# A change to a kernel

A Trainium2 kernel in raw Bass. Each change is traced through the code before it is run; then its result is given, and at the end why.

## The inputs

From the reference program:

~~~python
D_MODEL = 1024
BATCH = 1
SEQ = 256
DEPTH = 1
CHUNK = 64
Q_BLOCK = 128
DSA_HEADS = 8
DSA_HEAD_DIM = D_MODEL // DSA_HEADS
IDX_HEADS = 8
IDX_DIM = 64
IDX_TOPK_MAX = 256
GLA_HEADS = 4
GLA_DK = D_MODEL // 2 // GLA_HEADS
GLA_DV = D_MODEL // GLA_HEADS
GATE_RANK = 16
GATE_TAU = 16.0
N_EXPERTS = 32
TOP_K = 4
D_FF = D_MODEL
SWIGLU_LIMIT = 7.0
SWIGLU_ALPHA = 1.702
EXPERT_BLOCK = 128
EPS = 1e-6
IN_SIZES = (DSA_HEADS * DSA_HEAD_DIM, DSA_HEADS * DSA_HEAD_DIM, DSA_HEADS * DSA_HEAD_DIM,
            IDX_HEADS * IDX_DIM, IDX_DIM, IDX_HEADS,
            GLA_HEADS * GLA_DK, GLA_HEADS * GLA_DK, GLA_HEADS * GLA_DV, GLA_HEADS * GLA_DV,
            GATE_RANK, D_MODEL, D_MODEL)
IN_WIDTH = sum(IN_SIZES)
kernel_name = 'hybrid_dsa_gla_moe_adaln_block'
_drawn_inputs = setup_inputs
def setup_inputs(seed: int = 0) -> dict:
    key = jax.random.key(seed)
    ks = jax.random.split(key, 24)
    D = D_MODEL
    def nrm(k, shape, scale):
        return jax.random.normal(k, shape, jnp.float32) * scale
    return {
        'x': nrm(ks[0], (BATCH, SEQ, D), 1.0),
        'c': nrm(ks[1], (BATCH, D), 1.0),
        'w_ada': nrm(ks[2], (DEPTH, D, 6 * D), D ** -0.5),
        'b_ada': nrm(ks[3], (DEPTH, 6 * D), 0.02),
        'norm1_g': 1.0 + nrm(ks[4], (DEPTH, D), 0.02),
        'w_in': nrm(ks[5], (DEPTH, D, IN_WIDTH), D ** -0.5),
        'w_gate_lr': nrm(ks[6], (DEPTH, GATE_RANK, GLA_HEADS * GLA_DK), GATE_RANK ** -0.5),
        'b_gate': nrm(ks[7], (DEPTH, GLA_HEADS * GLA_DK), 0.1),
        'gla_norm_g': 1.0 + nrm(ks[8], (DEPTH, GLA_DV), 0.02),
        'w_branch_a': nrm(ks[9], (DEPTH, DSA_HEADS * DSA_HEAD_DIM, D), (DSA_HEADS * DSA_HEAD_DIM) ** -0.5),
        'w_branch_b': nrm(ks[10], (DEPTH, GLA_HEADS * GLA_DV, D), (GLA_HEADS * GLA_DV) ** -0.5),
        'w_out': nrm(ks[11], (DEPTH, D, D), D ** -0.5),
        'norm2_g': 1.0 + nrm(ks[12], (DEPTH, D), 0.02),
        'router_w': nrm(ks[13], (DEPTH, D, N_EXPERTS), D ** -0.5),
        'router_b': nrm(ks[14], (DEPTH, N_EXPERTS), 0.01),
        'w_gate_up': nrm(ks[15], (DEPTH, N_EXPERTS, D, 2 * D_FF), D ** -0.5),
        'b_gate_up': nrm(ks[16], (DEPTH, N_EXPERTS, 2 * D_FF), 0.02),
        'w_down': nrm(ks[17], (DEPTH, N_EXPERTS, D_FF, D), D_FF ** -0.5),
        'b_down': nrm(ks[18], (DEPTH, N_EXPERTS, D), 0.02),
        'final_g': 1.0 + nrm(ks[19], (D,), 0.02),
    }
def setup_inputs(seed=0):
    import zlib
    import numpy as np
    out = dict(_drawn_inputs(seed))
    spreads = {}
    factors = {'gla_norm_g': 3.889,
     'b_gate_up': 6.732,
     'b_down': 8.0,
     'final_g': 7.897,
     'router_b': 3.764}
    for name, (base, spread) in spreads.items():
        noise = np.random.default_rng([zlib.crc32(name.encode()), seed]).standard_normal(out[name].shape)
        drawn = base * np.exp(spread * noise) if base else spread * noise
        out[name] = __import__('jax').numpy.asarray(drawn.astype(out[name].dtype))
    for name, factor in factors.items():
        out[name] = (out[name] * factor).astype(out[name].dtype)
    return out
~~~

## The kernel

This version passes the check below. Parts that the changes do not touch are left out, as marked.

~~~python
import itertools
import math
from contextlib import ExitStack
import concourse.bass as bass
from concourse import mybir
F32 = mybir.dt.float32
I32 = mybir.dt.int32
BF16 = mybir.dt.bfloat16
ALU = mybir.AluOpType
ACT = mybir.ActivationFunctionType
AX = mybir.AxisListType
ds = bass.ds
P = 128
CHUNK = 64
EPS = 1e-6
IDX_DIM = 64
GATE_TAU = 16.0
TOP_K = 4
LIMIT = 7.0
ALPHA = 1.702
GATE_MOST = LIMIT / (1.0 + math.exp(-ALPHA * LIMIT))
HIDDEN = -1.0e30
GONE = -3.0e38
PAD = -2.0e38
SLOTS = 64
PLAN = (
# ... lines 27 to 44 left out
NUMBER = {name: n for n, (name, _) in enumerate(PLAN)}
TAKER = dict(PLAN)
FIRST = ["ada0", "ada1", "ada2", "colA", "xT0", "xT2", "ada3", "colB", "xT1", "xT3"]
TAKEN = [(name, TAKER[name]) for name in FIRST] + PLAN[10:]
OUT_COUNT = {name: 1 + sum(1 for _, w in TAKEN[:n] if w == who) for n, (name, who) in enumerate(TAKEN)}
PIECES = (
# ... lines 51 to 58 left out
PIECE_NO = {(kind, c): n for n, (kind, c, _) in enumerate(PIECES)}
def hybrid_block(nc, x, c, w_ada, b_ada, norm1_g, w_in, w_gate_lr, b_gate, gla_norm_g, w_branch_a, w_branch_b, w_out,
                 norm2_g, router_w, router_b, w_gate_up, b_gate_up, w_down, b_down, final_g, out):
    _, T, D = x.shape
    TT, KT = T // P, D // P
    H = D // P
    IH = 8
    GH = 4
    DV = D // GH
    NCH = T // CHUNK
    RANK = w_gate_lr.shape[1]
    E = w_gate_up.shape[1]
    MAXB = E + T * TOP_K // SLOTS
# ... lines 72 to 74 left out
    col, at = {}, 0
# ... lines 76 to 78 left out
    def columns(w, a, n):
        return w[0, :, a:a + n].rearrange("(k p) n -> p k n", p=P)
    def piece_source(kind, i):
        w = {"ada": w_ada, "wa": w_branch_a, "wb": w_branch_b, "wo": w_out}.get(kind, w_in)
        return columns(w, col.get(kind, 0) + 512 * i, 512)
    with ExitStack() as ctx:
        KB = 1024
        base = 16512
        def sb(name, at_kb, shape, dt=F32):
            return nc.alloc_sbuf_tensor_at(name, shape, dt, offset=base + int(at_kb * KB))
        def sem(name):
            return ctx.enter_context(nc.semaphore(name))
# ... lines 91 to 93 left out
        bd = sb("bd", 96, [E, D])
        bias3 = sb("bias3", 100, [3 * E, 2 * D], BF16)
        vb = sb("vb", 64, [P, TT, D])
        G = sb("G", 72, [P, GH * T])
# ... lines 98 to 101 left out
        S = [None, sb("S1", 72, [P, GH * DV]), sb("S2", 84, [P, GH * DV]), sb("S3", 92, [P, GH * DV])]
# ... lines 103 to 106 left out
        AT = sb("AT", 96, [P, 512])
        qiT = sb("qiT", 98, [P, IH // 2, T])
        kiT = sb("kiT", 102, [P, T])
        xs = sb("xs", 104, [P, TT, D])
# ... lines 111 to 136 left out
        gt2 = sb("gt2", 180, [P, D])
# ... lines 138 to 143 left out
        fgb = sb("fgb", 190, [P, D])
        ident = sb("ident", 194, [P, P])
# ... lines 146 to 148 left out
        before = sb("before", 195.5, [P, P])
# ... lines 150 to 154 left out
        def small(name, shape, dt=F32):
            n = 1
            for s in shape[1:]:
                n *= s
            t = sb(name, m_at[0], shape, dt)
            m_at[0] += (n * 4 + 31) // 32 * 32 / KB
            assert base + m_at[0] * KB <= 229368
            return t
# ... lines 163 to 176 left out
        sq = small("sq", [P, 8])
        sqe = small("sqe", [P, 8])
        root = small("root", [P, 8])
        rs = small("rs", [P, 8])
        rt_a = small("rt_a", [P, 8])
        rt_b = small("rt_b", [P, 8])
# ... lines 183 to 193 left out
        cumx = sb("cumx", 187.25, [P, E])
        le = sb("le", 187.5, [MAXB + 1, E])
        eofc = sb("eofc", 187.75, [MAXB + 1, 1])
        eofw = sb("eofw", 177, [MAXB + 1, 3 * E])
        first_slot = small("first_slot", [P, TT])
        steps8 = small("steps8", [P, T // SLOTS])
        over = sb("over", 188.25, [P, E, T // SLOTS])
# ... lines 201 to 210 left out
        primer = small("primer", [P, 14])
        usedf = small("usedf", [1, E])
        iota = small("iota", [P, SLOTS])
        warm = small("warm", [P, 2])
        param_rows = sb("param_rows", 144, [4 * KT + GH, P])
        rowt = sb("rowt", 176, [P, TT, 512])
        xg = sb("xg", 128, [P, 4, P])
        gx = sb("gx", 130, [P, 512])
        gcl = sb("gcl", 132, [P, 512])
        sig = sb("sig", 134, [P, 512])
        ucl = sb("ucl", 136, [P, 512])
        act_t = sb("act_t", 138, [P, 512])
        actT = sb("actT", 140, [P, 4, P])
        ysb = sb("ysb", 142, [P, 512])
        sel = sb("sel", 144, [P, TT, SLOTS])
        selw = sb("selw", 144.5, [P, TT, 2, SLOTS])
        selwT = sb("selwT", 145.5, [P, T])
        wT = sb("wT", 147, [E, T])
        esel = sb("esel", 148, [3 * E, SLOTS], BF16)
        final = sb("final", 0, [P, TT, D])
        junk2 = sb("junk2", 132, [P, D])
        bank = [ctx.enter_context(nc.psum_tensor(f"bank{i}", [P, 512], F32)) for i in range(8)]
        sum_bank = [[bank[6], bank[7]], [bank[4], bank[5]]]
        tile_full = sem("tile_full")
        out_act = sem("out_act")
        out_dve = sem("out_dve")
# ... lines 237 to 239 left out
        g2_in, fg_in, brow_in = sem("g2_in"), sem("fg_in"), sem("brow_in")
        modq_ready = sem("modq_ready")
        pool_step, dve_step, act_step = sem("pool_step"), sem("dve_step"), sem("act_step")
# ... lines 243 to 251 left out
        merged_ready, x2_ready, x2ss_ready, x2var_ready, x2root_ready, h2_ready = (
            sem(n) for n in ("merged_ready", "x2_ready", "x2ss_ready", "x2var_ready", "x2root_ready", "h2_ready"))
# ... lines 254 to 256 left out
        gu_in = [sem(f"gu_in{j}") for j in range(8)]
        dn_in = [sem(f"dn_in{j}") for j in range(4)]
        bgu_in, bd_in = sem("bgu_in"), sem("bd_in")
        gu_used = [sem(f"gu_used{j}") for j in range(8)]
        dn_used = [sem(f"dn_used{j}") for j in range(3)]
        bias3_ready = sem("bias3_ready")
        row_scaled, row_added = [sem(f"row_scaled{q}") for q in range(2)], sem("row_added")
        sel_ready, gath_full, gx_out, gxT_full, xg_out = (
            sem(n) for n in ("sel_ready", "gath_full", "gx_out", "gxT_full", "xg_out"))
        selw_ready, selwT_full, selw_out = sem("selw_ready"), sem("selwT_full"), sem("selw_out")
        gu_full, gcl_ready, ucl_ready, sig_ready, gs_ready, act_ready = (
            sem(n) for n in ("gu_full", "gcl_ready", "ucl_ready", "sig_ready", "gs_ready", "act_ready"))
        actT_full, actT_out, y_full, y_out, sc_full, acc_out = (
            sem(n) for n in ("actT_full", "actT_out", "y_full", "y_out", "sc_full", "acc_out"))
        numbers_ready = sem("numbers_ready")
        iota_ready, add_done, last_full = sem("iota_ready"), sem("add_done"), sem("last_full")
        fss_ready, fvar_ready, froot_ready, fin_ready, stored = (
            sem(n) for n in ("fss_ready", "fvar_ready", "froot_ready", "fin_ready", "stored"))
        def tile(name):
            return bank[NUMBER[name] % 8]
        def wait_tile(eng, name):
            eng.wait_ge(tile_full, NUMBER[name] + 1)
# ... lines 279 to 283 left out
        def wait_out(eng, name):
            eng.wait_ge(out_act if TAKER[name] == "A" else out_dve, OUT_COUNT[name])
        class Steps:
            def __init__(self, eng, own):
                self.eng, self.own, self.count, self.last = eng, own, {}, None
            def __call__(self, ins, signal=None):
# ... lines 290 to 292 left out
                self.last = (signal, self.count[signal.name])
            def settle(self):
                self.eng.wait_ge(*self.last)
        block = ctx.enter_context(nc.Block())
        @block.sync
        def _(sp):
            def load_expert_piece(e, j):
                if j < 8:
                    sp.dma_start(gu_slot[j][:], w_gate_up[0, e, j * P:(j + 1) * P, :] if isinstance(e, int) else
                                 w_gate_up[0, ds(e, 1), j * P:(j + 1) * P, :].rearrange("a p n -> p (a n)")).then_inc(gu_in[j], 16)
                else:
                    i = j - 8
                    rows = slice(2 * i * P, 2 * (i + 1) * P)
                    sp.dma_start(dn_slot[i][:].rearrange("p r n -> p (r n)"),
                                 w_down[0, e, rows, :].rearrange("(p r) n -> p (r n)", r=2) if isinstance(e, int) else
                                 w_down[0, ds(e, 1), rows, :].rearrange("a (p r) n -> p (a r n)", r=2)).then_inc(dn_in[i], 16)
            for n, (kind, i, last) in enumerate(PIECES):
                if n >= NP2:
                    wait_read(sp, PIECES[n - NP2][2])
                sp.dma_start(piece[n % NP2][:], piece_source(kind, i)).then_inc(piece_in[n % NP2], 16)
                if n == 3:
                    sp.dma_start(wsm[:, :, 0:96], columns(w_in, col["ki"], 96)).then_inc(wsm_in, 16)
                    sp.dma_start(wsm[:, :, 96:P], columns(w_in, col["lr"], 32)).then_inc(wsm_in, 16)
                if n == 4:
                    sp.dma_start(wgl[:], w_gate_lr[0]).then_inc(wgl_in, 16)
                if n == 7:
                    sp.dma_start(gng[:], gla_norm_g[0:1, :].to_broadcast([P, DV])).then_inc(late_in, 16)
                    sp.dma_start(wr[:], router_w[0].rearrange("(k p) n -> p k n", p=P)).then_inc(late_in, 16)
                    sp.dma_start(rb[:], router_b[0:1, :]).then_inc(late_in, 16)
                if kind in ("wa", "wb"):
                    wait_tile(sp, "o3")
                    load_expert_piece(0, 8 + 2 * (kind == "wb") + i)
            for j in range(8):
                user = [last for n, (_, _, last) in enumerate(PIECES) if n % NP2 == j // 2][-1]
                wait_read(sp, user)
                load_expert_piece(0, j)
            sp.wait_ge(tables_ready, 1)
            with sp.Fori(1, E) as e:
                free = sp.value_load(table_used[0:1, ds(e, 1)], min_val=1, max_val=MAXB + 1)
                for j in range(12):
                    here, used = (gu_in[j], gu_used[j]) if j < 8 else (dn_in[j - 8], (dn_used + [y_full])[j - 8])
                    sp.wait_ge(here, 16 * e)
                    sp.wait_ge(used, free)
                    load_expert_piece(e, j)
            for t in range(TT):
                sp.wait_ge(fin_ready, t + 1)
                sp.dma_start(out[0, t * P:(t + 1) * P, :], final[:, t, :]).then_inc(stored, 16)
            sp.wait_ge(stored, 16 * TT)
        @block.gpsimd
        def _(pool):
            step = Steps(pool, pool_step)
            step(nc.gpsimd.memset(ident[:], 0.0))
            step(nc.gpsimd.memset(ones[:], 1.0))
            step(nc.gpsimd.memset(inv32[:], 1.0 / 32))
            step(nc.gpsimd.memset(stack[:], 0.0))
            step(nc.gpsimd.iota(iota[:], [[1, SLOTS]], base=0, channel_multiplier=0, allow_small_or_imprecise_dtypes=True))
            step.settle()
            step(nc.gpsimd.affine_select(out=ident[:], in_=ident[:], compare_op=ALU.not_equal, fill=1.0, base=0,
                                         pattern=[[-1, P]], channel_multiplier=1))
            for q in range(4):
                v = stack[32 * q:32 * q + 32, :]
                step.settle()
                step(nc.gpsimd.affine_select(out=v, in_=v, compare_op=ALU.not_equal, fill=1.0, base=0,
                                             pattern=[[-1, 32]], channel_multiplier=1))
            step.settle()
            step(nc.gpsimd.affine_select(out=before[:], in_=ones[:], compare_op=ALU.is_gt, fill=0.0, base=0,
                                         pattern=[[1, P]], channel_multiplier=-1))
            step(nc.gpsimd.memset(reset[:], 1.0))
            step.settle()
            step(nc.gpsimd.memset(reset[:].rearrange("p (c i) -> p c i", i=CHUNK)[:, :, 0:1], 0.0), consts_ready)
            wait_out(pool, "AT")
            for half in range(2):
                v = AT[64 * half:64 * half + 64, :].rearrange("p (c i) -> p c i", i=CHUNK)
                step(nc.gpsimd.affine_select(out=v, in_=v, compare_op=ALU.is_ge, fill=0.0, base=0,
                                             pattern=[[0, 2 * GH], [1, CHUNK]], channel_multiplier=-1), at_masked)
            wait_tile(pool, "ya3")
            pool.dma_start(sc2g[:], norm2_g[0:1, :].to_broadcast([P, D])).then_inc(g2_in, 16)
            for part, dst in ((2, gt1), (3, sh2), (5, gt2), (4, fgb)):
                pool.dma_start(dst[:], b_ada[0:1, part * D:(part + 1) * D].to_broadcast([P, D])).then_inc(brow_in, 16)
            wait_tile(pool, "yT3")
            for i in range(3):
                pool.dma_start(bgu[E * i:E * (i + 1), :], b_gate_up[0]).then_inc(bgu_in, 16)
            pool.dma_start(bd[:], b_down[0]).then_inc(bd_in, 16)
            wait_out(pool, "ab5")
            pool.dma_start(fgb[:], final_g.rearrange("(a n) -> a n", a=1).to_broadcast([P, D])).then_inc(fg_in, 16)
            step(nc.gpsimd.iota(steps8[:], [[SLOTS, T // SLOTS]], base=0, channel_multiplier=0,
                                allow_small_or_imprecise_dtypes=True))
            step.settle()
            step(nc.gpsimd.memset(steps8[:, 0:1], -1.0))
            for i in range(3):
                step(nc.gpsimd.iota(expert_no[E * i:E * (i + 1), :], [[0, 1]], base=0, channel_multiplier=1,
                                    allow_small_or_imprecise_dtypes=True))
                step.settle()
            step(nc.gpsimd.iota(number[:], [[0, 1]], base=0, channel_multiplier=1,
                                allow_small_or_imprecise_dtypes=True), numbers_ready)
        @block.scalar
        def _(act):
            step = Steps(act, act_step)
            A = nc.scalar.activation
# ... lines 392 to 394 left out
            act.dma_start(param_rows[4 * KT:4 * KT + GH, :], b_gate[0].rearrange("(h p) -> h p", p=P)).then_inc(param_in, 16)
            act.dma_start(xs[:], x[0].rearrange("(t p) n -> p t n", p=P)).then_inc(x_in, 16)
            def take(name, *ops):
                wait_tile(act, name)
                for n, (o, i, f, kw) in enumerate(ops):
                    ins = A(o, i, f, **kw)
                    if n == len(ops) - 1:
                        step(ins, out_act)
                    else:
                        step(ins)
# ... lines 405 to 435 left out
            def take_qk(dst, kind, i):
                take(f"{kind}{i}", (dst[:, 2 * i:2 * i + 2, :].rearrange("p a b -> p (a b)"), tile(f"{kind}{i}")[:], ACT.Copy, {}))
# ... lines 438 to 511 left out
            def take_sig(dst, kind, i):
                take(f"{kind}{i}", (dst[:, 2 * i:2 * i + 2, :].rearrange("p a b -> p (a b)"), tile(f"{kind}{i}")[:], ACT.Sigmoid, {}))
# ... lines 514 to 536 left out
            def take_partial(t):
                take(f"rp{t}", (rpart[:, t * P:(t + 1) * P], tile(f"rp{t}")[:, 0:P], ACT.Copy, {}))
# ... lines 539 to 552 left out
                act.wait_ge(rneg_ready, t + 1)
                step(A(eexp[:, t, :], lg[:, t, 0:E], ACT.Exp, bias=nr8[:, t:t + 1]), rexp_ready)
            act.wait_ge(gath_full, 1)
            step(A(gx[:], bank[6][:], ACT.Copy), gx_out)
            act.wait_ge(gxT_full, 1)
            step(A(xg[:].rearrange("p j s -> p (j s)"), bank[7][:], ACT.Copy), xg_out)
            take("wt", (wT[:], tile("wt")[0:E, 0:T], ACT.Copy, {}))
            act.wait_ge(tables_ready, 1)
            nb = act.value_load(table_n[0:1, 0:1], min_val=1, max_val=MAXB)
            with act.Fori(0, nb) as g:
                g1_ = act.snap(g + 1)
                g2_ = act.snap(g + 2)
                act.wait_ge(gu_full, g1_)
                A(sig[:], bank[0][:], ACT.Sigmoid, scale=ALPHA).then_inc(sig_ready, 1)
                act.wait_ge(gath_full, g2_)
                A(gx[:], bank[2][:], ACT.Copy).then_inc(gx_out, 1)
                act.wait_ge(actT_full, g1_)
                A(actT[:].rearrange("p c s -> p (c s)"), bank[4][:], ACT.Copy).then_inc(actT_out, 1)
                act.wait_ge(gxT_full, g2_)
                A(xg[:].rearrange("p j s -> p (j s)"), bank[3][:], ACT.Copy).then_inc(xg_out, 1)
                act.wait_ge(selwT_full, g1_)
                A(selwT[:], bank[1][:, 0:T], ACT.Copy).then_inc(selw_out, 1)
                act.wait_ge(y_full, g2_)
                A(ysb[:], bank[5][:], ACT.Copy).then_inc(y_out, 1)
            step(A(warm[:, 0:1], ident[:, 0:1], ACT.Sqrt))
            for t in range(TT):
                act.wait_ge(add_done, t + 1)
                step(A(junk2[:], xs[:, t, :], ACT.Square, accum_out=sq[:, t:t + 1]), fss_ready)
                step.settle()
            act.wait_ge(fvar_ready, 1)
            step(A(root[:, 0:TT], sqe[:, 0:TT], ACT.Sqrt), froot_ready)
        @block.vector
        def _(dve):
            V = nc.vector
            step = Steps(dve, dve_step)
            def chain(ins, signal=None):
                step(ins, signal)
                step.settle()
            def inverse_root(n, count, seen, var_ready, root_ready, first=0):
                c_ = slice(first, first + n)
                dve.wait_ge(*seen)
                chain(V.tensor_scalar(sqe[:, c_], sq[:, c_], 1.0 / count, EPS, ALU.mult, ALU.add), var_ready)
                dve.wait_ge(root_ready, 1 if n > 1 else first + 1)
                chain(V.reciprocal(rt_a[:, c_], root[:, c_]))
                chain(V.tensor_tensor(rt_b[:, c_], rt_a[:, c_], rt_a[:, c_], ALU.mult))
                chain(V.tensor_tensor(rt_b[:, c_], rt_b[:, c_], sqe[:, c_], ALU.mult))
                chain(V.tensor_scalar(rt_b[:, c_], rt_b[:, c_], -0.5, 1.5, ALU.mult, ALU.add))
                chain(V.tensor_tensor(rs[:, c_], rt_a[:, c_], rt_b[:, c_], ALU.mult))
            dve.wait_ge(csig_ready, 1)
            chain(V.tensor_tensor(csig[:], csig[:], ccol, ALU.mult))
            step(V.tensor_copy(silc[:], csig[:].unsqueeze(2).to_broadcast([P, KT, 32])), silc_ready)
# ... lines 604 to 691 left out
            def logits(g):
# ... lines 693 to 699 left out
                L = prob[g % 4][:].rearrange("p (h s) -> p h s", h=n)
# ... lines 701 to 774 left out
            def second_norm(t):
                dve.wait_ge(x2ss_ready, 2 * t + 2)
                chain(V.tensor_tensor(sq[:, t:t + 1], sq[:, t:t + 1], sq[:, TT + t:TT + t + 1], ALU.add))
                inverse_root(1, D, (x2ss_ready, 2 * t + 2), x2var_ready, x2root_ready, first=t)
                for half in range(2):
                    cols_ = slice(512 * half, 512 * half + 512)
                    step(V.scalar_tensor_tensor(h2[:, t, cols_], h2[:, t, cols_], rs[:, t:t + 1], sh2[:, cols_],
                                                ALU.mult, ALU.add), h2_ready)
# ... lines 783 to 829 left out
            second_norm(1)
            for n, s_ in enumerate(gu_used + dn_used + [y_full]):
                step(V.memset(primer[:, n:n + 1], 0.0), s_)
            step(V.memset(primer[:, 13:14], 0.0), acc_out)
            step(V.memset(selwT[:], 0.0), selw_out)
            step(V.memset(ysb[:], 0.0), y_out)
            step(V.memset(lg[:, :, E:E + TOP_K], PAD))
            for t in range(TT):
# ... lines 838 to 883 left out
            def select(e):
                for t in range(TT):
                    ins = V.tensor_scalar(sel[:, t, :], iota[:], slot_id[:, t, ds(e, 1)], None, ALU.is_equal)
                ins.then_inc(sel_ready, 1)
            def select_weights(e, g):
                one = slice(0, 1) if isinstance(e, int) else ds(e, 1)
                V.tensor_scalar(esel[:], ones[0:3 * E, 0:SLOTS], of_block[:, g], None, ALU.mult)
                for t in range(TT):
                    ins = V.tensor_scalar(selw[:, t, :, :], iota[:].unsqueeze(1).to_broadcast([P, 2, SLOTS]),
                                          slot_id[:, t, one], wts[:, t, one], ALU.is_equal, ALU.mult)
                ins.then_inc(selw_ready, 1)
            select_weights(0, slice(0, 1))
            def add_rows(g1_):
                dve.wait_ge(sc_full, g1_)
                for q in range(2):
                    cols_ = slice(512 * q, 512 * q + 512)
                    dve.wait_ge(row_added if q else acc_out, g1_)
                    for t in range(TT):
                        ins = V.tensor_tensor(rowt[:, t, :], sum_bank[t][q][:], gt2[:, cols_], ALU.mult)
                    ins.then_inc(row_scaled[q], 1)
                    dve.wait_ge(row_scaled[q], g1_)
                    for t in range(TT):
                        ins = V.tensor_tensor(xs[:, t, cols_], xs[:, t, cols_], rowt[:, t, :], ALU.add)
                    ins.then_inc(acc_out if q else row_added, 1)
            nb = dve.value_load(table_n[0:1, 0:1], min_val=1, max_val=MAXB)
            with dve.Fori(0, nb) as g:
                g1_ = dve.snap(g + 1)
                e = dve.value_load(table_e[0:1, ds(g + 1, 1)], min_val=0, max_val=E - 1)
                dve.wait_ge(gath_full, g1_)
                dve.wait_ge(selw_ready, g1_)
                V.tensor_scalar(iota[:], iota[:], float(SLOTS), None, ALU.add).then_inc(iota_ready, 1)
                dve.wait_ge(iota_ready, g1_)
                select(e)
                add_rows(g1_)
                dve.wait_ge(gu_full, g1_)
                V.tensor_scalar(ucl[:], bank[1][:], LIMIT + 1.0, 1.0 - LIMIT, ALU.min, ALU.max).then_inc(ucl_ready, 1)
                dve.wait_ge(sig_ready, g1_)
                V.scalar_tensor_tensor(gcl[:], bank[0][:], LIMIT, sig[:], ALU.min, ALU.mult).then_inc(gs_ready, 1)
                dve.wait_ge(gs_ready, g1_)
                V.scalar_tensor_tensor(act_t[:], gcl[:], GATE_MOST, ucl[:], ALU.min, ALU.mult).then_inc(act_ready, 1)
                dve.wait_ge(selwT_full, g1_)
                select_weights(e, ds(g + 1, 1))
            dve.wait_ge(acc_out, dve.snap(nb + 1))
            for t in range(TT):
                dve.wait_ge(last_full, t + 1)
                for q in range(2):
                    ins = V.tensor_tensor(rowt[:, q, :], sum_bank[t][q][:], gt2[:, 512 * q:512 * q + 512], ALU.mult)
                chain(ins)
                chain(V.tensor_tensor(xs[:, t, :], xs[:, t, :], rowt[:].rearrange("p q n -> p (q n)"), ALU.add), add_done)
            inverse_root(TT, D, (fss_ready, TT), fvar_ready, froot_ready)
            dve.wait_ge(fg_in, 16)
            dve.wait_ge(gu_in[0], 16 * E)
            for t in range(TT):
                step(V.scalar_tensor_tensor(final[:, t, :], xs[:, t, :], rs[:, t:t + 1], fgb[:], ALU.mult, ALU.mult), fin_ready)
        @block.tensor
        def _(pe):
            M = nc.tensor.matmul
            filled = [0]
            def begin(name):
                assert PLAN[filled[0]][0] == name, (PLAN[filled[0]][0], name)
                if filled[0] >= 8:
                    wait_out(pe, PLAN[filled[0] - 8][0])
                filled[0] += 1
                return tile(name)
            def full(ins):
                ins.then_inc(tile_full, 1)
# ... lines 950 to 985 left out
            pe.wait_ge(param_in, 64)
            nc.tensor.transpose(bank[7][:, 0:4 * KT + GH], param_rows[:], ident[0:4 * KT + GH, 0:4 * KT + GH]).then_inc(param_full, 1)
            pe.wait_ge(silc_ready, 1)
            def modulation_columns(ps, a, i):
# ... lines 990 to 1190 left out
            for t in range(TT):
                for half in range(2):
                    pe.wait_ge(h2_ready, 2 * t + half + 1)
                    transposes(f"hh{2 * t + half}", h2, t, half)
                ps = begin(f"rp{t}")
# ... lines 1196 to 1211 left out
            full(M(ps[:, 2 * E:3 * E], ones[:], chosen[:, 1, :], start=False, stop=True))
            def gather(into, also=None):
                for t in range(TT):
                    for q in range(2):
                        ins = M(into[64 * q:64 * q + 64, :], sel[:, t, :], h2[:, t, 512 * q:512 * q + 512],
                                start=(t == 0), stop=(t == TT - 1))
                        if also is not None and t == 0 and q == 0:
                            ins.then_inc(also, 1)
                ins.then_inc(gath_full, 1)
            def gather_transposes(into):
                for j in range(4):
                    ins = nc.tensor.transpose(into[:, j * P:(j + 1) * P], gx[:, j * P:(j + 1) * P], ident[:])
                ins.then_inc(gxT_full, 1)
            pe.wait_ge(sel_ready, 1)
            gather(bank[6])
            ps = begin("te")
            pe.wait_ge(eofc_ready, 1)
            full(M(ps[0:3 * E, 0:MAXB + 1], eofw[:], ident[0:MAXB + 1, 0:MAXB + 1], start=True, stop=True))
            pe.wait_ge(gx_out, 1)
            gather_transposes(bank[7])
            ps = begin("wt")
            pe.wait_ge(wts_ready, TT)
            for t in range(TT):
                ins = nc.tensor.transpose(ps[0:E, t * P:(t + 1) * P], wts[:, t, :], ident[:])
            full(ins)
            def scatter():
                for t in range(TT):
                    for q in range(2):
                        ins = M(sum_bank[t][q][:], selwT[64 * q:64 * q + 64, t * P:(t + 1) * P], ysb[64 * q:64 * q + 64, :],
                                start=True, stop=True)
                ins.then_inc(sc_full, 1)
            pe.wait_ge(bias3_ready, 1)
            pe.wait_ge(tables_ready, 1)
            nb = pe.value_load(table_n[0:1, 0:1], min_val=1, max_val=MAXB)
            wait_out(pe, "te")
            wait_out(pe, "wt")
            with pe.Fori(0, nb) as g:
                g1_ = pe.snap(g + 1)
                g2_ = pe.snap(g + 2)
                landed = pe.value_load(table_w[0:1, ds(g, 1)], min_val=16, max_val=16 * E)
                pe.wait_ge(xg_out, g1_)
                pe.wait_ge(selw_ready, g1_)
                pe.wait_ge(selw_out, g1_)
                for k in range(KT):
                    pe.wait_ge(gu_in[k], landed)
                    for u in range(2):
                        for q in range(2):
                            cols_ = slice(1024 * u + 512 * q, 1024 * u + 512 * q + 512)
                            ins = M(bank[u][64 * q:64 * q + 64, :], xg[:, k % 4, 64 * (k // 4):64 * (k // 4) + 64],
                                    gu_slot[k][:, cols_], start=(k == 0), stop=(k == KT - 1))
                    ins.then_inc(gu_used[k] if k < KT - 1 else gu_full, 1)
                    if k == 0:
                        for u in range(2):
                            for q in range(2):
                                cols_ = slice(1024 * u + 512 * q, 1024 * u + 512 * q + 512)
                                M(bank[u][64 * q:64 * q + 64, :], esel[:], bias3[:, cols_], start=False, stop=False)
                        pe.wait_ge(y_out, g1_)
                        scatter()
                pe.wait_ge(sel_ready, g2_)
                gather(bank[2], gu_used[KT - 1])
                pe.wait_ge(ucl_ready, g1_)
                for t in range(TT):
                    ins = nc.tensor.transpose(bank[1][:, t * P:(t + 1) * P], selw[:, t, :, :].rearrange("p a s -> p (a s)"), ident[:])
                ins.then_inc(selwT_full, 1)
                pe.wait_ge(acc_out, g2_)
                pe.wait_ge(act_ready, g1_)
                for j in range(4):
                    ins = nc.tensor.transpose(bank[4][:, j * P:(j + 1) * P], act_t[:].rearrange("p (i m r) -> p i r m", i=2, r=2)[:, j // 2, j % 2, :], ident[:])
                ins.then_inc(actT_full, 1)
                pe.wait_ge(gx_out, g2_)
                gather_transposes(bank[3])
                pe.wait_ge(actT_out, g1_)
                for f in range(KT):
                    if f % 2 == 0:
                        pe.wait_ge(dn_in[f // 2], landed)
                    for q in range(2):
                        ins = M(bank[5][64 * q:64 * q + 64, :], actT[:, f % 4, 64 * (f // 4):64 * (f // 4) + 64],
                                dn_slot[f // 2][:, f % 2, 512 * q:512 * q + 512], start=(f == 0), stop=(f == KT - 1))
                    if f % 2 == 1:
                        ins.then_inc(dn_used[f // 2] if f < KT - 1 else y_full, 1)
            pe.wait_ge(bd_in, 16)
            wait_out(pe, "wt")
            pe.wait_ge(acc_out, pe.snap(nb + 1))
            def bias_rows(t):
                for q in range(2):
                    M(sum_bank[t][q][:], wT[:, t * P:(t + 1) * P], bd[:, 512 * q:512 * q + 512], start=True, stop=False)
            def last_rows(t):
                for q in range(2):
                    ins = M(sum_bank[t][q][:], selwT[64 * q:64 * q + 64, t * P:(t + 1) * P], ysb[64 * q:64 * q + 64, :],
                            start=False, stop=True)
                ins.then_inc(last_full, 1)
            bias_rows(0)
            pe.wait_ge(selw_out, pe.snap(nb + 1))
            pe.wait_ge(y_out, pe.snap(nb + 1))
            last_rows(0)
            bias_rows(1)
            last_rows(1)
_INS = ['x', 'c', 'w_ada', 'b_ada', 'norm1_g', 'w_in', 'w_gate_lr', 'b_gate', 'gla_norm_g', 'w_branch_a', 'w_branch_b',
        'w_out', 'norm2_g', 'router_w', 'router_b', 'w_gate_up', 'b_gate_up', 'w_down', 'b_down', 'final_g']
def kernel(**inputs):
    import numpy as np
    import concourse.bacc as bacc
    from concourse.bass_utils import run_bass_kernel_spmd
    nc = bacc.Bacc("TRN2", target_bir_lowering=False, num_devices=1)
    arrays, args = {}, []
    for name in _INS:
        a = np.ascontiguousarray(inputs[name])
        arrays[f"in_{name}"] = a
        args.append(nc.dram_tensor(f"in_{name}", a.shape, mybir.dt.from_np(a.dtype), kind="ExternalInput").ap())
    out = nc.dram_tensor("out_0", inputs['x'].shape, F32, kind="ExternalOutput").ap()
    hybrid_block(nc, *args, out)
    r = run_bass_kernel_spmd(nc, [arrays], core_ids=[0])
    return r.results[0]["out_0"]
~~~

## The check

Each version is built for the chip and then run in the instruction-level simulator with its race detector on. The run must end, and the outputs must be finite and agree with the reference within bounds. A version can fail by a data race, a semaphore race, a deadlock, NaN or inf, wrong values, a read of memory that it has not written, or a refusal by the build. The simulator fills memory that was never written with NaN and refuses most reads of bytes that still belong to an earlier tile.

## Change 1, to the kernel above

~~~diff
--- before.py
+++ after.py
@@ -194,7 +194,7 @@
         cumx = sb("cumx", 187.25, [P, E])
         le = sb("le", 187.5, [MAXB + 1, E])
         eofc = sb("eofc", 187.75, [MAXB + 1, 1])
-        eofw = sb("eofw", 177, [MAXB + 1, 3 * E])
+        eofw = sb("eofw", 149, [MAXB + 1, 3 * E])
         first_slot = small("first_slot", [P, TT])
         steps8 = small("steps8", [P, T // SLOTS])
         over = sb("over", 188.25, [P, E, T // SLOTS])
@@ -213,7 +213,7 @@
         iota = small("iota", [P, SLOTS])
         warm = small("warm", [P, 2])
         param_rows = sb("param_rows", 144, [4 * KT + GH, P])
-        rowt = sb("rowt", 176, [P, TT, 512])
+        gt2q = sb("gt2q", 176, [P, 512])
         xg = sb("xg", 128, [P, 4, P])
         gx = sb("gx", 130, [P, 512])
         gcl = sb("gcl", 132, [P, 512])
@@ -230,7 +230,9 @@
         final = sb("final", 0, [P, TT, D])
         junk2 = sb("junk2", 132, [P, D])
         bank = [ctx.enter_context(nc.psum_tensor(f"bank{i}", [P, 512], F32)) for i in range(8)]
-        sum_bank = [[bank[6], bank[7]], [bank[4], bank[5]]]
+        sum_bank = [[bank[6], bank[7]], [bank[0], bank[1]]]
+        gu_bank = [bank[4], bank[5]]
+        x_bank, a_bank = bank[2], bank[3]
         tile_full = sem("tile_full")
         out_act = sem("out_act")
         out_dve = sem("out_dve")
@@ -260,18 +262,18 @@
         gu_used = [sem(f"gu_used{j}") for j in range(8)]
         dn_used = [sem(f"dn_used{j}") for j in range(3)]
         bias3_ready = sem("bias3_ready")
-        row_scaled, row_added = [sem(f"row_scaled{q}") for q in range(2)], sem("row_added")
+        gate_ready, final_ready, scaled_act, scaled_dve = (sem(n) for n in ("gate_ready", "final_ready", "scaled_act", "scaled_dve"))
         sel_ready, gath_full, gx_out, gxT_full, xg_out = (
             sem(n) for n in ("sel_ready", "gath_full", "gx_out", "gxT_full", "xg_out"))
         selw_ready, selwT_full, selw_out = sem("selw_ready"), sem("selwT_full"), sem("selw_out")
         gu_full, gcl_ready, ucl_ready, sig_ready, gs_ready, act_ready = (
             sem(n) for n in ("gu_full", "gcl_ready", "ucl_ready", "sig_ready", "gs_ready", "act_ready"))
-        actT_full, actT_out, y_full, y_out, sc_full, acc_out = (
-            sem(n) for n in ("actT_full", "actT_out", "y_full", "y_out", "sc_full", "acc_out"))
+        actT_full, actT_out, y_full, y_out, sc_full = (
+            sem(n) for n in ("actT_full", "actT_out", "y_full", "y_out", "sc_full"))
         numbers_ready = sem("numbers_ready")
         iota_ready, add_done, last_full = sem("iota_ready"), sem("add_done"), sem("last_full")
-        fss_ready, fvar_ready, froot_ready, fin_ready, stored = (
-            sem(n) for n in ("fss_ready", "fvar_ready", "froot_ready", "fin_ready", "stored"))
+        fss_ready, fvar_ready, froot_ready, rs_ready, stored = (
+            sem(n) for n in ("fss_ready", "fvar_ready", "froot_ready", "rs_ready", "stored"))
         def tile(name):
             return bank[NUMBER[name] % 8]
         def wait_tile(eng, name):
@@ -335,9 +337,11 @@
                     sp.wait_ge(used, free)
                     load_expert_piece(e, j)
             for t in range(TT):
-                sp.wait_ge(fin_ready, t + 1)
-                sp.dma_start(out[0, t * P:(t + 1) * P, :], final[:, t, :]).then_inc(stored, 16)
-            sp.wait_ge(stored, 16 * TT)
+                for q, scaled in enumerate((scaled_dve, scaled_act)):
+                    cols_ = slice(512 * q, 512 * q + 512)
+                    sp.wait_ge(scaled, t + 1)
+                    sp.dma_start(out[0, t * P:(t + 1) * P, cols_], final[:, t, cols_]).then_inc(stored, 16)
+            sp.wait_ge(stored, 32 * TT)
         @block.gpsimd
         def _(pool):
             step = Steps(pool, pool_step)
@@ -385,6 +389,20 @@
                 step.settle()
             step(nc.gpsimd.iota(number[:], [[0, 1]], base=0, channel_multiplier=1,
                                 allow_small_or_imprecise_dtypes=True), numbers_ready)
+            wait_out(pool, "ab7")
+            pool.wait_ge(h2_ready, 4)
+            for q in range(2):
+                step.settle()
+                step(nc.gpsimd.tensor_copy(gt2q[64 * q:64 * q + 64, :], gt2[64 * q:64 * q + 64, 512 * q:512 * q + 512]), gate_ready)
+            pool.wait_ge(bd_in, 16)
+            step.settle()
+            step(nc.gpsimd.tensor_tensor(bd[:], bd[:], gt2[0:E, :], ALU.mult), gate_ready)
+            pool.wait_ge(fg_in, 16)
+            pool.wait_ge(gu_in[0], 16 * E)
+            for t in range(TT):
+                pool.wait_ge(add_done, 2 * t + 2)
+                step.settle()
+                step(nc.gpsimd.tensor_tensor(final[:, t, :], xs[:, t, :], fgb[:], ALU.mult), final_ready)
         @block.scalar
         def _(act):
             step = Steps(act, act_step)
@@ -553,9 +571,9 @@
                 act.wait_ge(rneg_ready, t + 1)
                 step(A(eexp[:, t, :], lg[:, t, 0:E], ACT.Exp, bias=nr8[:, t:t + 1]), rexp_ready)
             act.wait_ge(gath_full, 1)
-            step(A(gx[:], bank[6][:], ACT.Copy), gx_out)
+            step(A(gx[:], x_bank[:], ACT.Copy), gx_out)
             act.wait_ge(gxT_full, 1)
-            step(A(xg[:].rearrange("p j s -> p (j s)"), bank[7][:], ACT.Copy), xg_out)
+            step(A(xg[:].rearrange("p j s -> p (j s)"), x_bank[:], ACT.Copy), xg_out)
             take("wt", (wT[:], tile("wt")[0:E, 0:T], ACT.Copy, {}))
             act.wait_ge(tables_ready, 1)
             nb = act.value_load(table_n[0:1, 0:1], min_val=1, max_val=MAXB)
@@ -563,24 +581,29 @@
                 g1_ = act.snap(g + 1)
                 g2_ = act.snap(g + 2)
                 act.wait_ge(gu_full, g1_)
-                A(sig[:], bank[0][:], ACT.Sigmoid, scale=ALPHA).then_inc(sig_ready, 1)
+                A(sig[:], gu_bank[0][:], ACT.Sigmoid, scale=ALPHA).then_inc(sig_ready, 1)
                 act.wait_ge(gath_full, g2_)
-                A(gx[:], bank[2][:], ACT.Copy).then_inc(gx_out, 1)
+                A(gx[:], x_bank[:], ACT.Copy).then_inc(gx_out, 1)
                 act.wait_ge(actT_full, g1_)
-                A(actT[:].rearrange("p c s -> p (c s)"), bank[4][:], ACT.Copy).then_inc(actT_out, 1)
+                A(actT[:].rearrange("p c s -> p (c s)"), a_bank[:], ACT.Copy).then_inc(actT_out, 1)
                 act.wait_ge(gxT_full, g2_)
-                A(xg[:].rearrange("p j s -> p (j s)"), bank[3][:], ACT.Copy).then_inc(xg_out, 1)
+                A(xg[:].rearrange("p j s -> p (j s)"), x_bank[:], ACT.Copy).then_inc(xg_out, 1)
                 act.wait_ge(selwT_full, g1_)
-                A(selwT[:], bank[1][:, 0:T], ACT.Copy).then_inc(selw_out, 1)
-                act.wait_ge(y_full, g2_)
-                A(ysb[:], bank[5][:], ACT.Copy).then_inc(y_out, 1)
+                act.wait_ge(sc_full, g1_)
+                A(selwT[:], gu_bank[1][:, 0:T], ACT.Copy).then_inc(selw_out, 1)
             step(A(warm[:, 0:1], ident[:, 0:1], ACT.Sqrt))
             for t in range(TT):
-                act.wait_ge(add_done, t + 1)
-                step(A(junk2[:], xs[:, t, :], ACT.Square, accum_out=sq[:, t:t + 1]), fss_ready)
-                step.settle()
+                for q in range(2):
+                    act.wait_ge(add_done, 2 * t + q + 1)
+                    step.settle()
+                    step(A(junk2[:, 0:512], xs[:, t, 512 * q:512 * q + 512], ACT.Square, accum_out=sq[:, 2 * q + t:2 * q + t + 1]),
+                         fss_ready)
             act.wait_ge(fvar_ready, 1)
             step(A(root[:, 0:TT], sqe[:, 0:TT], ACT.Sqrt), froot_ready)
+            act.wait_ge(rs_ready, 1)
+            for t in range(TT):
+                act.wait_ge(final_ready, t + 1)
+                step(A(final[:, t, 512:D], final[:, t, 512:D], ACT.Copy, scale=rs[:, t:t + 1]), scaled_act)
         @block.vector
         def _(dve):
             V = nc.vector
@@ -588,7 +611,7 @@
             def chain(ins, signal=None):
                 step(ins, signal)
                 step.settle()
-            def inverse_root(n, count, seen, var_ready, root_ready, first=0):
+            def inverse_root(n, count, seen, var_ready, root_ready, first=0, done=None):
                 c_ = slice(first, first + n)
                 dve.wait_ge(*seen)
                 chain(V.tensor_scalar(sqe[:, c_], sq[:, c_], 1.0 / count, EPS, ALU.mult, ALU.add), var_ready)
@@ -597,7 +620,7 @@
                 chain(V.tensor_tensor(rt_b[:, c_], rt_a[:, c_], rt_a[:, c_], ALU.mult))
                 chain(V.tensor_tensor(rt_b[:, c_], rt_b[:, c_], sqe[:, c_], ALU.mult))
                 chain(V.tensor_scalar(rt_b[:, c_], rt_b[:, c_], -0.5, 1.5, ALU.mult, ALU.add))
-                chain(V.tensor_tensor(rs[:, c_], rt_a[:, c_], rt_b[:, c_], ALU.mult))
+                chain(V.tensor_tensor(rs[:, c_], rt_a[:, c_], rt_b[:, c_], ALU.mult), done)
             dve.wait_ge(csig_ready, 1)
             chain(V.tensor_tensor(csig[:], csig[:], ccol, ALU.mult))
             step(V.tensor_copy(silc[:], csig[:].unsqueeze(2).to_broadcast([P, KT, 32])), silc_ready)
@@ -830,7 +853,6 @@
             second_norm(1)
             for n, s_ in enumerate(gu_used + dn_used + [y_full]):
                 step(V.memset(primer[:, n:n + 1], 0.0), s_)
-            step(V.memset(primer[:, 13:14], 0.0), acc_out)
             step(V.memset(selwT[:], 0.0), selw_out)
             step(V.memset(ysb[:], 0.0), y_out)
             step(V.memset(lg[:, :, E:E + TOP_K], PAD))
@@ -893,18 +915,7 @@
                                           slot_id[:, t, one], wts[:, t, one], ALU.is_equal, ALU.mult)
                 ins.then_inc(selw_ready, 1)
             select_weights(0, slice(0, 1))
-            def add_rows(g1_):
-                dve.wait_ge(sc_full, g1_)
-                for q in range(2):
-                    cols_ = slice(512 * q, 512 * q + 512)
-                    dve.wait_ge(row_added if q else acc_out, g1_)
-                    for t in range(TT):
-                        ins = V.tensor_tensor(rowt[:, t, :], sum_bank[t][q][:], gt2[:, cols_], ALU.mult)
-                    ins.then_inc(row_scaled[q], 1)
-                    dve.wait_ge(row_scaled[q], g1_)
-                    for t in range(TT):
-                        ins = V.tensor_tensor(xs[:, t, cols_], xs[:, t, cols_], rowt[:, t, :], ALU.add)
-                    ins.then_inc(acc_out if q else row_added, 1)
+            dve.wait_ge(gate_ready, 3)
             nb = dve.value_load(table_n[0:1, 0:1], min_val=1, max_val=MAXB)
             with dve.Fori(0, nb) as g:
                 g1_ = dve.snap(g + 1)
@@ -914,27 +925,27 @@
                 V.tensor_scalar(iota[:], iota[:], float(SLOTS), None, ALU.add).then_inc(iota_ready, 1)
                 dve.wait_ge(iota_ready, g1_)
                 select(e)
-                add_rows(g1_)
                 dve.wait_ge(gu_full, g1_)
-                V.tensor_scalar(ucl[:], bank[1][:], LIMIT + 1.0, 1.0 - LIMIT, ALU.min, ALU.max).then_inc(ucl_ready, 1)
+                V.tensor_scalar(ucl[:], gu_bank[1][:], LIMIT + 1.0, 1.0 - LIMIT, ALU.min, ALU.max).then_inc(ucl_ready, 1)
                 dve.wait_ge(sig_ready, g1_)
-                V.scalar_tensor_tensor(gcl[:], bank[0][:], LIMIT, sig[:], ALU.min, ALU.mult).then_inc(gs_ready, 1)
+                V.scalar_tensor_tensor(gcl[:], gu_bank[0][:], LIMIT, sig[:], ALU.min, ALU.mult).then_inc(gs_ready, 1)
                 dve.wait_ge(gs_ready, g1_)
                 V.scalar_tensor_tensor(act_t[:], gcl[:], GATE_MOST, ucl[:], ALU.min, ALU.mult).then_inc(act_ready, 1)
                 dve.wait_ge(selwT_full, g1_)
                 select_weights(e, ds(g + 1, 1))
-            dve.wait_ge(acc_out, dve.snap(nb + 1))
+                dve.wait_ge(y_full, dve.snap(g + 2))
+                V.tensor_tensor(ysb[:], a_bank[:], gt2q[:], ALU.mult).then_inc(y_out, 1)
             for t in range(TT):
                 dve.wait_ge(last_full, t + 1)
                 for q in range(2):
-                    ins = V.tensor_tensor(rowt[:, q, :], sum_bank[t][q][:], gt2[:, 512 * q:512 * q + 512], ALU.mult)
-                chain(ins)
-                chain(V.tensor_tensor(xs[:, t, :], xs[:, t, :], rowt[:].rearrange("p q n -> p (q n)"), ALU.add), add_done)
-            inverse_root(TT, D, (fss_ready, TT), fvar_ready, froot_ready)
-            dve.wait_ge(fg_in, 16)
-            dve.wait_ge(gu_in[0], 16 * E)
-            for t in range(TT):
-                step(V.scalar_tensor_tensor(final[:, t, :], xs[:, t, :], rs[:, t:t + 1], fgb[:], ALU.mult, ALU.mult), fin_ready)
+                    cols_ = slice(512 * q, 512 * q + 512)
+                    step(V.tensor_tensor(xs[:, t, cols_], sum_bank[t][q][:], xs[:, t, cols_], ALU.add), add_done)
+            dve.wait_ge(fss_ready, 2 * TT)
+            chain(V.tensor_tensor(sq[:, 0:TT], sq[:, 0:TT], sq[:, TT:2 * TT], ALU.add))
+            inverse_root(TT, D, (fss_ready, 2 * TT), fvar_ready, froot_ready, done=rs_ready)
+            for t in range(TT):
+                dve.wait_ge(final_ready, t + 1)
+                step(V.tensor_scalar(final[:, t, 0:512], final[:, t, 0:512], rs[:, t:t + 1], None, ALU.mult), scaled_dve)
         @block.tensor
         def _(pe):
             M = nc.tensor.matmul
@@ -1223,28 +1234,31 @@
                     ins = nc.tensor.transpose(into[:, j * P:(j + 1) * P], gx[:, j * P:(j + 1) * P], ident[:])
                 ins.then_inc(gxT_full, 1)
             pe.wait_ge(sel_ready, 1)
-            gather(bank[6])
+            gather(x_bank)
             ps = begin("te")
             pe.wait_ge(eofc_ready, 1)
             full(M(ps[0:3 * E, 0:MAXB + 1], eofw[:], ident[0:MAXB + 1, 0:MAXB + 1], start=True, stop=True))
             pe.wait_ge(gx_out, 1)
-            gather_transposes(bank[7])
+            gather_transposes(x_bank)
             ps = begin("wt")
             pe.wait_ge(wts_ready, TT)
             for t in range(TT):
                 ins = nc.tensor.transpose(ps[0:E, t * P:(t + 1) * P], wts[:, t, :], ident[:])
             full(ins)
-            def scatter():
-                for t in range(TT):
-                    for q in range(2):
-                        ins = M(sum_bank[t][q][:], selwT[64 * q:64 * q + 64, t * P:(t + 1) * P], ysb[64 * q:64 * q + 64, :],
-                                start=True, stop=True)
-                ins.then_inc(sc_full, 1)
+            def scatter(t, last=False):
+                for q in range(2):
+                    ins = M(sum_bank[t][q][:], selwT[64 * q:64 * q + 64, t * P:(t + 1) * P], ysb[64 * q:64 * q + 64, :],
+                            start=False, stop=last)
+                return ins
+            pe.wait_ge(gate_ready, 3)
+            wait_out(pe, "wt")
+            for t in range(TT):
+                for q in range(2):
+                    M(sum_bank[t][q][:], wT[:, t * P:(t + 1) * P], bd[:, 512 * q:512 * q + 512], start=True, stop=False)
             pe.wait_ge(bias3_ready, 1)
             pe.wait_ge(tables_ready, 1)
             nb = pe.value_load(table_n[0:1, 0:1], min_val=1, max_val=MAXB)
             wait_out(pe, "te")
-            wait_out(pe, "wt")
             with pe.Fori(0, nb) as g:
                 g1_ = pe.snap(g + 1)
                 g2_ = pe.snap(g + 2)
@@ -1257,55 +1271,42 @@
                     for u in range(2):
                         for q in range(2):
                             cols_ = slice(1024 * u + 512 * q, 1024 * u + 512 * q + 512)
-                            ins = M(bank[u][64 * q:64 * q + 64, :], xg[:, k % 4, 64 * (k // 4):64 * (k // 4) + 64],
+                            ins = M(gu_bank[u][64 * q:64 * q + 64, :], xg[:, k % 4, 64 * (k // 4):64 * (k // 4) + 64],
                                     gu_slot[k][:, cols_], start=(k == 0), stop=(k == KT - 1))
                     ins.then_inc(gu_used[k] if k < KT - 1 else gu_full, 1)
                     if k == 0:
                         for u in range(2):
                             for q in range(2):
                                 cols_ = slice(1024 * u + 512 * q, 1024 * u + 512 * q + 512)
-                                M(bank[u][64 * q:64 * q + 64, :], esel[:], bias3[:, cols_], start=False, stop=False)
-                        pe.wait_ge(y_out, g1_)
-                        scatter()
+                                M(gu_bank[u][64 * q:64 * q + 64, :], esel[:], bias3[:, cols_], start=False, stop=False)
                 pe.wait_ge(sel_ready, g2_)
-                gather(bank[2], gu_used[KT - 1])
+                gather(x_bank, gu_used[KT - 1])
+                pe.wait_ge(y_out, g1_)
+                scatter(0)
                 pe.wait_ge(ucl_ready, g1_)
                 for t in range(TT):
-                    ins = nc.tensor.transpose(bank[1][:, t * P:(t + 1) * P], selw[:, t, :, :].rearrange("p a s -> p (a s)"), ident[:])
+                    ins = nc.tensor.transpose(gu_bank[1][:, t * P:(t + 1) * P], selw[:, t, :, :].rearrange("p a s -> p (a s)"), ident[:])
                 ins.then_inc(selwT_full, 1)
-                pe.wait_ge(acc_out, g2_)
                 pe.wait_ge(act_ready, g1_)
                 for j in range(4):
-                    ins = nc.tensor.transpose(bank[4][:, j * P:(j + 1) * P], act_t[:].rearrange("p (i m r) -> p i r m", i=2, r=2)[:, j // 2, j % 2, :], ident[:])
+                    ins = nc.tensor.transpose(a_bank[:, j * P:(j + 1) * P], act_t[:].rearrange("p (i m r) -> p i r m", i=2, r=2)[:, j // 2, j % 2, :], ident[:])
                 ins.then_inc(actT_full, 1)
                 pe.wait_ge(gx_out, g2_)
-                gather_transposes(bank[3])
+                gather_transposes(x_bank)
+                scatter(1).then_inc(sc_full, 1)
                 pe.wait_ge(actT_out, g1_)
                 for f in range(KT):
                     if f % 2 == 0:
                         pe.wait_ge(dn_in[f // 2], landed)
                     for q in range(2):
-                        ins = M(bank[5][64 * q:64 * q + 64, :], actT[:, f % 4, 64 * (f // 4):64 * (f // 4) + 64],
+                        ins = M(a_bank[64 * q:64 * q + 64, :], actT[:, f % 4, 64 * (f // 4):64 * (f // 4) + 64],
                                 dn_slot[f // 2][:, f % 2, 512 * q:512 * q + 512], start=(f == 0), stop=(f == KT - 1))
                     if f % 2 == 1:
                         ins.then_inc(dn_used[f // 2] if f < KT - 1 else y_full, 1)
-            pe.wait_ge(bd_in, 16)
-            wait_out(pe, "wt")
-            pe.wait_ge(acc_out, pe.snap(nb + 1))
-            def bias_rows(t):
-                for q in range(2):
-                    M(sum_bank[t][q][:], wT[:, t * P:(t + 1) * P], bd[:, 512 * q:512 * q + 512], start=True, stop=False)
-            def last_rows(t):
-                for q in range(2):
-                    ins = M(sum_bank[t][q][:], selwT[64 * q:64 * q + 64, t * P:(t + 1) * P], ysb[64 * q:64 * q + 64, :],
-                            start=False, stop=True)
-                ins.then_inc(last_full, 1)
-            bias_rows(0)
             pe.wait_ge(selw_out, pe.snap(nb + 1))
             pe.wait_ge(y_out, pe.snap(nb + 1))
-            last_rows(0)
-            bias_rows(1)
-            last_rows(1)
+            for t in range(TT):
+                scatter(t, last=True).then_inc(last_full, 1)
 _INS = ['x', 'c', 'w_ada', 'b_ada', 'norm1_g', 'w_in', 'w_gate_lr', 'b_gate', 'gla_norm_g', 'w_branch_a', 'w_branch_b',
         'w_out', 'norm2_g', 'router_w', 'router_b', 'w_gate_up', 'b_gate_up', 'w_down', 'b_down', 'final_g']
 def kernel(**inputs):
~~~

### Trace

1. Diff in order:
   - `eofw` moves from 177 to 149 KB. `rowt` (176) goes and `gt2q` [P,512] takes 176.
   - `sum_bank` becomes 6,7 / 0,1, `gu_bank` 4,5, `x_bank` 2, `a_bank` 3.
   - Semaphores `row_*`, `acc_out`, `fin_ready` go; `gate_ready`, `final_ready`, `scaled_*`, `rs_ready` come.
   - SP stores half rows.
   - Pool builds `gt2q`, gates `bd`, and forms `final = xs*fgb`.
   - ACT uses the new banks, loses the `ysb` copy, gains `wait_ge(sc_full, g1_)`, squares halves and scales half of `final`.
   - DVE loses `add_rows`, gains the `ysb` write and `xs` half adds.
   - PE writes bias rows first, then scatters with `start=False`, split into `scatter(0)` and `scatter(1)`.

2. SBUF addresses. T=256, E=32, MAXB=32+1024/64=48. `eofw` is 96*4=384 bytes, 149 to 149.375. Printed neighbours: `wT` 147 to 148, `esel` 148 to 148.125 (64 bf16), `selwT` 145.5 to 146.5. No printed overlap. `gt2q` is 2 KB, 176 to 178, below `gt2` at 180, and `eofw` has left 177. Lines 111 to 136 are left out, so other tenants of both places are unseen.

3. Is the gate right in layout and time? `ysb` rows 64q..64q+63 hold columns 512q..512q+511. Pool copies `gt2[64*q:64*q+64, 512*q:512*q+512]` to the same partitions, and `gt2` holds one row on all partitions, so each element meets its own gate. Pool first waits for `ab7` and `h2_ready` 4, the last of `second_norm(1)`. Which modulation tile completes `gt2` is in omitted lines; `ab7` is the highest one named. `gate_ready` gets 2 copies + 1 multiply = 3, with `settle` between, and DVE and PE wait for 3.

4. Is `bd` gated safely? Pool waits `bd_in` 16, then multiplies `bd` by `gt2[0:E, :]`, all SBUF on partitions 0 to 31, legal on GpSimd. PE reads `bd` only after `gate_ready` 3 and `wT` after `wait_out(pe, "wt")`. The sum (wts·b_down)*gt2 equals wts·(b_down*gt2).

5. Could the accumulation lose a partial sum? Bias matmuls with `start=True` cover each sum bank once. The Trainium skill's PSUM page says `first_mm` clears the bits over the whole bank on written quadrants, so any other group there would break the sum. In the loop, gate/up and `selw` transposes write 4 and 5, gathers and their transposes 2, `actT` and down 3. Banks 6,7,0,1 receive only scatters with `start=False`. Trip 0 adds zeros from memset `selwT` and `ysb`; trip g adds block g-1; the closing pair adds block nb-1. All nb blocks counted once.

6. Row tiles: scatter q=0 reads partitions 0..63 into banks 6/0, q=1 partitions 64..127 into 7/1. Different row tiles within a scatter hit different banks. Bias at row tile 0 into 1 is followed by row tile 64 there only after trip 0's `gu_full`-fed waits (`ucl_ready` lies before `scatter(1)`); for bank 7, before `scatter(0)` stand `sel_ready` and many matmuls in other banks. For bank 7, the bias matmuls read 32 rows (`wT`, `bd`) and the scatters 64, so the two are not of one tiling mode. No overlap appears.

7. Bank 2 reuse. Preloop: gather, `gath_full` 1, ACT copy `gx_out` 1, transposes after that wait, `gxT_full` 1, `xg_out` 1. Trip 0 waits `xg_out` 1 before gathering again, then `gx_out` 2 before transposes. Trip 5: `xg_out` 6, `gx_out` 7. Each overwrite follows the read.

8. Do "te" or "wt" sit in bank 2, or "te" in 0 or 1, where bias now precedes `wait_out(pe, "te")`? PLAN is omitted, so their numbers cannot be formed. The move kept only "wt" ahead of bias, and the te wait still precedes writes to 4,5. This remains unseen rather than found.

9. Bank 3. Trip g: transposes, `actT_full` g+1, ACT `actT_out` g+1, down matmuls after that wait, `y_full` g+2 (one from `primer`), DVE reads `a_bank`, `y_out` g+2. Next trip waits `y_out` g+2 before `scatter(0)`, which precedes the transposes. Ordered for g=0, middle and last.

10. Banks 4,5. `selw` transposes enter 5 after `ucl_ready` g+1. The next gate/up matmuls wait `selw_out` g+2, issued after ACT read bank 5. Bank 4 is read by `sig` and by `gcl`; PE's `act_ready` wait follows both. Closed.

11. Removed `ysb` copy and `add_rows`: who protects `selwT` and `ysb`? ACT rewrites `selwT` after `sc_full` g+1, raised by `scatter(1)`, the last reader. DVE rewrites `ysb` after `y_full` g+2, raised by a later matmul. `sel` keeps `gath_full`, `iota` keeps `selw_ready`, `selw` and `esel` keep `selwT_full`. `act_t` of the next trip follows `y_full`, past its transposes.

12. Circular waits? Trip 0: PE reaches `gu_full` 1 with `selw_out` 1 and, later, `scatter(0)` with `y_out` 1, both from the memsets. DVE does `select`, giving `sel_ready` 2, independent of PE's later steps. ACT `gx` needs the gather only. PE gets `ucl_ready`, `act_ready`, `gx_out`, raises `sc_full`, then needs `actT_out`, which precedes ACT's `sc_full` wait. DVE's final wait needs the down matmuls, which need no later DVE work. Last trip: same; PE then waits `selw_out` and `y_out` nb+1, both exactly reached. Pool's `h2_ready` comes before DVE's `gate_ready` wait. No cycle.

13. The tail. `add_done` climbs 1 to 4 in order t0q0, t0q1, t1q0, t1q1. ACT waits 2t+q+1 and writes `sq` columns 0,2,1,3. DVE waits `fss_ready` 4 and adds 0:2 with 2:4: right pairs. `junk2[:, 0:512]` overlays `gcl`, whose last read precedes `last_full`. `add_done` adds take one PSUM and one SBUF input, legal.

14. `final` (0 to 8 KB) overlays weight slot space. Pool waits `gu_in[0]` 16*32 and `add_done`, which follows PE's last read. DVE and ACT scale disjoint halves after `final_ready` t+1, with `rs` settled by DVE and `rs_ready` 1 for ACT. ACT's [P,1] scale pointer is an operand form the engine takes. SP waits each half and stores 4*16=64=32*TT.

15. Weighing. No printed fault was met. The riskiest accesses are the accumulation left open across the whole loop, closed by `start=False` plus bank separation, and the placements at 149 and 176 KB and the bank of "te", which omitted lines decide. A pass is forecast, with a race or overwrite there as the remainder.

Verdict before the run: it passes the check (chance of passing: 80 in 100).

### Result

The version passed the check. It also gave the right result on a Trainium2 chip.

## Why change 1 passed

A near version failed with a data race:

~~~text
RaceCondition: Serialization hazard (Pool instruction with Q7 core 4 writing SBUF partitions 64-79 then Pool instruction with Q7 core 0 writing SBUF partitions 64-79): the earlier instruction is Pool instruction #36 and engine Pool is only synchronized with Pool instructions through #35 when the current instruction issues; two Q7 cores both reading, or both writing, the same 16 SBUF partitions at the same time can corrupt data and hang the Pool engine (seen on trn2 hardware). Make the Pool engine wait for the earlier instruction's completion before it issues the current one.
Earlier instruction:
[cut]
~~~

From that version to this one (the hunks that bear on the fault; 5 others are left out):

~~~diff
--- before.py
+++ after.py
@@ -393,6 +393,8 @@
             pool.wait_ge(h2_ready, 4)
             for q in range(2):
+                step.settle()
                 step(nc.gpsimd.tensor_copy(gt2q[64 * q:64 * q + 64, :], gt2[64 * q:64 * q + 64, 512 * q:512 * q + 512]), gate_ready)
             pool.wait_ge(bd_in, 16)
+            step.settle()
             step(nc.gpsimd.tensor_tensor(bd[:], bd[:], gt2[0:E, :], ALU.mult), gate_ready)
             pool.wait_ge(fg_in, 16)
~~~

The easiest place to break is on Pool, between `iota(number[:]` and the two copies into `gt2q`. With cores counted from an operand's start partition, an instruction starting at 0 gives partitions 64-79 to core 4, while `gt2q[64 * q:64 * q + 64, :]` at q=1 starts at 64 and gives them to core 0. The near version had no `step.settle()` in that loop. Its message names core 4 writing 64-79 under #36, then core 0 writing them, with Pool synchronized only through #35.

The pair is likely the `number` iota and the q=1 copy. The q=0 copy covers 0-63 and uses cores 0-3, so it cannot be the earlier one. `number`'s shape is not printed. `wait_out(pool, "ab7")` and `pool.wait_ge(h2_ready, 4)` did not count as waits on that iota.

In the passing version, `step.settle()` at q=0 waits on `numbers_ready`, the iota's own signal. The settle before the `bd` multiply waits for the q=1 copy, so the later start-0 `final` multiplies, which use core 4 on 64-79, also come after it.

The Trainium skill's GPSIMD page adds that consecutive Pool instructions are no barrier between cores.

The trace in hindsight. Step 3 decided it only in passing: "with `settle` between" notes the right lines, but as support for the count of 3. No step asked which Q7 core serves partitions 64-79 when the start moves from 0 to 64. The pass was therefore forecast without closing this risk, and step 15 named other accesses as the riskiest. Steps 2, 3 and 8 rested on left-out lines: other tenants near 149 and 176 KB, the tile that completes `gt2`, and the bank of "te". The simulator pass shows no fault from them there, and the correct chip result agrees. Steps 5, 7, 9 and 10 recount correctly, and their bank order held.

To carry over. When a change adds Pool compute instructions whose operands start at different partitions, work out which core serves each 16-partition group in each one, and look for a Pool wait or an explicit drain that covers the earlier instruction's completion before a different core also reads, or also writes, the same group.
